# A change to a kernel

A Trainium2 kernel in Tile. Each change is traced through the code before it is run; then its result is given, and at the end why.

## The inputs

From the reference program:

~~~python
D_MODEL = 1024
BATCH = 1
SEQ = 1024
DEPTH = 1
DEC_BATCH = 8
DEC_SEQ = 1
PAST_LEN = 8192
PAGE_SIZE = 128
GLA_HEADS = 4
GLA_DK = D_MODEL // 2 // GLA_HEADS
GLA_DV = D_MODEL // GLA_HEADS
GLA_KEY_WIDTH = GLA_HEADS * GLA_DK
GLA_VAL_WIDTH = GLA_HEADS * GLA_DV
GATE_RANK = 16
GATE_TAU = 16.0
CHUNK = 64
POOL_WINDOWS = (2, 4, 8, 16)
POOL_GROUPS = 4
POOL_WIDTH = D_MODEL
POOL_GROUP_DIM = POOL_WIDTH // POOL_GROUPS
POOL_HIST = max(POOL_WINDOWS) - 1
N_MEM = 256
XA_HEADS = 4
XA_HEAD_DIM = D_MODEL // XA_HEADS
XA_WIDTH = XA_HEADS * XA_HEAD_DIM
N_BRANCH = 3
BRANCH_WIDTH = D_MODEL
EPS = 1e-6
SPLITS = (GLA_KEY_WIDTH, GLA_KEY_WIDTH, GLA_VAL_WIDTH, GLA_VAL_WIDTH, GATE_RANK,
          POOL_WIDTH, POOL_WIDTH, XA_WIDTH, XA_WIDTH, N_BRANCH * D_MODEL)
N_IN = sum(SPLITS)
kernel_name = 'gla_pool_xattn_hybrid_step'
_drawn_inputs = setup_inputs
def setup_inputs(seed: int = 0) -> dict:
    key = jax.random.key(seed)
    ks = jax.random.split(key, 24)
    f32 = jnp.float32
    nrm = lambda kk, shape, scale: jax.random.normal(kk, shape, f32) * scale
    return {
        'x_prompt': nrm(ks[0], (BATCH, SEQ, D_MODEL), 1.0),
        'x_sample': nrm(ks[1], (DEC_BATCH, DEC_SEQ, D_MODEL), 1.0),
        'mem_prompt': nrm(ks[2], (BATCH, N_MEM, D_MODEL), 1.0),
        'cache_mem_k': nrm(ks[3], (DEPTH, DEC_BATCH, N_MEM, XA_HEADS, XA_HEAD_DIM), 1.0),
        'cache_mem_v': nrm(ks[4], (DEPTH, DEC_BATCH, N_MEM, XA_HEADS, XA_HEAD_DIM), 1.0),
        'state_gla': nrm(ks[5], (DEPTH, DEC_BATCH, GLA_HEADS, GLA_DK, GLA_DV), 1.0),
        'state_pool': nrm(ks[6], (DEPTH, DEC_BATCH, POOL_HIST, POOL_WIDTH), 1.0),
        'w_in': nrm(ks[7], (DEPTH, D_MODEL, N_IN), D_MODEL ** -0.5),
        'w_a2': nrm(ks[8], (DEPTH, GATE_RANK, GLA_KEY_WIDTH), GATE_RANK ** -0.5),
        'b_a': nrm(ks[9], (DEPTH, GLA_KEY_WIDTH), 0.1),
        'gla_gain': 1.0 + nrm(ks[10], (DEPTH, GLA_VAL_WIDTH), 0.1),
        'pool_w': nrm(ks[11], (DEPTH, POOL_GROUPS, POOL_GROUP_DIM, POOL_GROUP_DIM), POOL_GROUP_DIM ** -0.5),
        'pool_scale': 1.0 + nrm(ks[12], (DEPTH, POOL_WIDTH), 0.1),
        'w_mk': nrm(ks[13], (DEPTH, D_MODEL, XA_WIDTH), D_MODEL ** -0.5),
        'w_mv': nrm(ks[14], (DEPTH, D_MODEL, XA_WIDTH), D_MODEL ** -0.5),
        'w_branch': nrm(ks[15], (DEPTH, N_BRANCH, BRANCH_WIDTH, D_MODEL), BRANCH_WIDTH ** -0.5),
        'w_out': nrm(ks[16], (DEPTH, D_MODEL, D_MODEL), D_MODEL ** -0.5),
        'norm_gain': 1.0 + nrm(ks[17], (DEPTH, D_MODEL), 0.1),
        'final_gain': 1.0 + nrm(ks[18], (D_MODEL,), 0.1),
    }
def setup_inputs(seed=0):
    import zlib
    import numpy as np
    out = dict(_drawn_inputs(seed))
    spreads = {}
    factors = {}
    for name, (base, spread) in spreads.items():
        noise = np.random.default_rng([zlib.crc32(name.encode()), seed]).standard_normal(out[name].shape)
        drawn = base * np.exp(spread * noise) if base else spread * noise
        out[name] = __import__('jax').numpy.asarray(drawn.astype(out[name].dtype))
    for name, factor in factors.items():
        out[name] = (out[name] * factor).astype(out[name].dtype)
    return out
~~~

## The kernel

This version passes the check below. Parts that the changes do not touch are left out, as marked.

~~~python
import math
from contextlib import ExitStack
import concourse.bass as bass
import concourse.tile as tile
from concourse import mybir
from concourse.masks import make_identity
from concourse._compat import with_exitstack
F32 = mybir.dt.float32
F32R = mybir.dt.float32r
I32 = mybir.dt.int32
U8 = mybir.dt.uint8
BF16 = mybir.dt.bfloat16
# ... lines 13 to 15 left out
P = 128
D = 1024
T = 1024
NS = 8
TT = T + NS
NK = D // P
NH = 4
DK = 128
DV = 256
NM = 256
EPS = 1e-6
TAU = 16.0
CH = ((0, 384), (384, 384), (768, 264))
HT = TT // 2
QT = HT // 2
CT = 256
GATE = 16
NE = 30
NR = 15
WORK_A, WORK_B = 497.6, 108.0
WINDOWS = (2, 4, 8, 16)
HIST = 15
# ... lines 38 to 44 stand in the diff
                 x_p, x_s, mem, ck, cv, st_gla, st_pool, w_in, w_a2, b_a, gla_gain,
                 pool_w, pool_scale, w_mk, w_mv, w_branch, w_out, norm_gain, final_gain,
                 y_p, y_s, o_mk, o_mv, o_gla_p, o_pool_p, o_gla_s, o_pool_s):
    nc = tc.nc
    x_p, x_s, mem = x_p[0], x_s[:, 0, :], mem[0]
    ck, cv, st_gla, st_pool = ck[0], cv[0], st_gla[0], st_pool[0]
    w_in, w_a2, b_a, gla_gain = w_in[0], w_a2[0], b_a[0], gla_gain[0]
    pool_w, pool_scale, w_mk, w_mv = pool_w[0], pool_scale[0], w_mk[0], w_mv[0]
    w_branch, w_out, norm_gain = w_branch[0], w_out[0], norm_gain[0]
    y_p, y_s = y_p[0], y_s[:, 0, :]
    o_mk, o_mv = (o[0, 0].rearrange("m h d -> m (h d)") for o in (o_mk, o_mv))
    o_gla_p, o_pool_p, o_gla_s, o_pool_s = o_gla_p[0, 0], o_pool_p[0, 0], o_gla_s[0], o_pool_s[0]
    nosync = mybir.DependencyInfo(mybir.DependencyClass.NoSync, mybir.DependencyReason.DATA)
    table = {"load": None, "others": [], "exps": [], "new": []}
    def exp_ln_table():
        load = nc.scalar.add_instruction(mybir.InstLoadActFuncSet(
            act_func_set_id=EXP_LN_SET, name=nc.get_next_instruction_name(), engine=nc.scalar.engine,
            ins=[], outs=[]))
        for i in table["others"]:
            tc.add_manual_dep(load.ins, i.ins.name, nosync, reason="table set")
        table["load"], table["others"] = load, []
    def act(out, x, func, **kw):
        i = nc.scalar.activation(out, x, func, **kw)
        if func in (AF.Sigmoid, AF.Silu):
            table["others"].append(i)
            for e in table["exps"]:
                tc.add_manual_dep(i.ins, e.ins.name, nosync, reason="table set")
        else:
            tc.add_manual_dep(i.ins, table["load"].ins.name, nosync, reason="table set")
            table["new"].append(i)
        return i
# ... lines 76 to 78 left out
    cp = ctx.enter_context(tc.tile_pool(name="cp", bufs=1))
    dr = ctx.enter_context(tc.tile_pool(name="dr", bufs=1, space=bass.MemoryType.DRAM))
    ep = ctx.enter_context(tc.tile_pool(name="ep", bufs=NE))
    wk = ctx.enter_context(tc.tile_pool(name="wk", bufs=1))
    ps = ctx.enter_context(tc.tile_pool(name="ps", bufs=1, space=bass.MemoryType.PSUM))
    ctx.enter_context(tc.manual_schedule(engines={nc.tensor.engine, nc.sync.engine}))
    def PX():
        return ps.tile([P, 512], F32, tag="px", name="px", bufs=6)
    def PZ():
        return ps.tile([P, 512], F32, tag="pz", name="pz", bufs=2)
    def shaped(t, shape):
# ... lines 90 to 93 left out
        elif len(shape) == 3:
            t = t.rearrange("p (a b c) -> p a b c", a=shape[0], b=shape[1])
        return t
    def E(shape, dt=F32, name="e"):
        return shaped(ep.tile([P, EW], dt, tag="e", name=name), shape)
    def R(shape, dt=F32, name="r"):
        return shaped(wk.tile([P, HT], dt, tag="ring", name=name, bufs=NR), shape)
    def V(shape, dt=F32, name="v"):
        return shaped(wk.tile([P, HT], dt, tag="own", name=name, bufs=4), shape)
    def WS(shape, name="ws"):
        return shaped(wk.tile([P, 512], F32, tag="ws", name=name, bufs=2), shape)
    def RAW(name):
        return wk.tile([P, 4, CT], F32, tag="raw", name=name, bufs=3)
    def W2(name, dt=F32R):
        return wk.tile([P, 4, P], dt, tag="w2", name=name, bufs=8)
    def Q(name):
        return wk.tile([P, QT], F32, tag="q", name=name, bufs=5)
    def tiny(w, name="t", bufs=7):
        return wk.tile([P, 16], F32, tag="t", name=name, bufs=bufs)[:, :w]
    ident = cp.tile([P, P], F32, name="ident")
    make_identity(nc, ident)
    smask = cp.tile([P, CT], U8, name="smask")
# ... lines 116 to 122 left out
    rows = R([P], name="rows")
    nc.vector.memset(rows, 0.0)
    def vectors():
        t = PX()
        nc.tensor.transpose(t[:, :32], rows[:32], ident[:32, :32])
        with tc.issue_after(last["r"].ins):
            nc.vector.tensor_copy(vec, t[:, :32])
    ngain, ggain, pscale, bav = vec[:, 0:8], vec[:, 8:16], vec[:, 16:24], vec[:, 24:28]
# ... lines 131 to 135 left out
    for g, w in enumerate(WINDOWS):
# ... lines 137 to 140 left out
    for g, w in enumerate(WINDOWS):
# ... lines 142 to 149 left out
    nc.vector.tensor_reduce(gm[:, 0:2], ident.rearrange("p (j e r) -> p e j r", j=4, e=2), axis=AX.XY, op=ALU.add)
    nc.vector.tensor_tensor(gm[:, 2:3], gm[:, 0:1], gm[:, 1:2], op=ALU.subtract)
    second_copy, copy_sign = gm[:, 1:2], gm[:, 2:3]
    ssq = cp.tile([P, 16], F32, name="ssq")
    nc.vector.memset(ssq, 1.0)
    smp = cp.tile([P, 32 * NS], F32, name="smp")
    brs = [cp.tile([P, NK, NS], F32, name=f"brs{n}") if n != 1 else smp[:, :NK * NS].rearrange("p (k b) -> p k b", k=NK)
           for n in range(3)]
    als = cp.tile([P, NS], F32, name="als")
    als_parts = cp.tile([P, NS], F32R, name="alsp")
    S_XQ, S_Q, S_K, S_V, S_U = 0, 8, 12, 16, 24
    def smp_of(j, n=1):
        return smp[:, NS * j:NS * (j + n)].rearrange("p (a b) -> p a b", a=n)
    def scratch(n, name, shape):
        return [dr.tile(list(shape), F32, name=f"{name}{i}") for i in range(n)]
# ... lines 165 to 171 stand in the diff
    w2_scr = scratch(NH, "w2s", (P, 2, P))
    q_scr, k_scr = (scratch(2, s, PAIR) for s in ("qsc", "ksc"))
    vt_scr = scratch(NH, "vtsc", (T, DV))
    u_scr, xq_raw = (scratch(4, s, PAIR) for s in ("usc", "xqsc"))
    mix_scr = [None if n == 0 else scratch(4, f"mixsc{n}_", (P, 2, T)) for n in range(3)]
    on_scr = scratch(NH, "onsc", (DV // 32, 32, 2, 4, 2, 64))
    m_scr = [scratch(4, f"msc{n}_", PAIR) for n in range(3)]
    br_scr = [scratch(4, f"brsc{n}_", PAIR) for n in range(3)]
    last = {}
    def split(dst_hi, dst_lo, src, scale=None):
        if scale is None:
            last["hi"] = nc.scalar.activation(dst_hi, src, AF.Copy)
            last["lo"] = nc.vector.tensor_tensor(dst_lo, src, dst_hi.bitcast(F32), op=ALU.subtract)
        else:
            nc.scalar.activation(dst_hi, src, AF.Copy, scale=scale)
            nc.vector.scalar_tensor_tensor(dst_lo, src, scale, dst_hi.bitcast(F32), op0=ALU.mult, op1=ALU.subtract)
    def split_r(src, shape, name, scale=None):
        hi, lo = R(shape, F32R, name + "h"), R(shape, F32R, name + "l")
        split(hi, lo, src, scale)
        return hi, lo
    def split_in(x, shape, name, scale=None):
        hi, lo = R(shape, F32R, name + "h"), x.bitcast(F32R)
        split(hi, lo, x, scale)
        return hi, lo
    def mm3(out, lh, ll, rh, rl, start, stop, more=False):
        nc.tensor.matmul(out, lhsT=lh, rhs=rh, start=start, stop=False, skip_group_check=more)
        nc.tensor.matmul(out, lhsT=lh, rhs=rl, start=False, stop=False, skip_group_check=more)
        nc.tensor.matmul(out, lhsT=ll, rhs=rh, start=False, stop=stop, skip_group_check=more)
    def rstd_of(ssq, inv_n, parts=P, more=None):
# ... lines 201 to 204 left out
        if more is None:
            nc.vector.tensor_scalar(v, ssq, inv_n, EPS, op0=ALU.mult, op1=ALU.add)
            act(r, v, AF.Ln)
        else:
            act(r, ssq, AF.Ln, scale=inv_n, bias=more)
            nc.vector.scalar_tensor_tensor(v, ssq, inv_n, more, op0=ALU.mult, op1=ALU.add)
        nc.vector.tensor_scalar(hv, v, -0.5, None, op0=ALU.mult)
        last["rr"] = act(r, r, AF.Exp, scale=-0.5)
        if n == 1:
            nc.vector.scalar_tensor_tensor(q, r, hv, r, op0=ALU.mult, op1=ALU.mult)
        else:
            nc.vector.tensor_tensor(q, r, r, op=ALU.mult)
            nc.vector.tensor_tensor(q, q, hv, op=ALU.mult)
        last["r"] = nc.vector.scalar_tensor_tensor(r, q, 1.5, r, op0=ALU.add, op1=ALU.mult)
        return r
    xs_t = E([D], name="xs")[:NS]
    x_t, memx = [], []
    def load_x(tb):
        x_t.append(E([D], name=f"x{tb}"))
        nc.sync.dma_start(out=x_t[tb], in_=x_p[tb * P:(tb + 1) * P, :])
    wa = R([NK, 32], name="wa")
# ... lines 226 to 228 left out
    ORDER = (2, 1, 0)
    class Pair:
        def __init__(self, src, dst, s0=None, gated=None, turned=False, branch=None):
            self.src, self.dst, self.s0, self.gated, self.raw = src, dst, s0, gated, [None, None]
            self.turned, self.branch = turned, branch
        def load(self, i, queue=nc.sync):
            raw = RAW("raw")
            queue.dma_start(out=raw, in_=self.src.rearrange("(k p) n -> p k n", p=P)[:, 4 * i:4 * i + 4])
            self.raw[i] = raw
        def operands(self):
            lo, hi = self.raw
            a11, a12, a21, a22 = lo[:, :, :P], hi[:, :, :P], lo[:, :, P:], hi[:, :, P:]
            def of(x, y, op, s=None):
                s = wk.tile([P, 4, P], F32, tag="ws", name="ws", bufs=2) if s is None else s
                nc.vector.tensor_tensor(s, x, y, op=op)
                return s
            def parts(src, name):
                h, l = W2(name + "h"), W2(name + "l")
                split(h, l, src)
                return h, l
            yield parts(a11, "a11")
            yield parts(a12, "a12")
            s1 = of(a21, a22, ALU.add)
            s2 = of(s1, a11, ALU.subtract)
            yield parts(s2, "s2")
            yield parts(s1, "s1")
            yield parts(of(a11, a21, ALU.subtract), "s3")
            yield parts(of(a12, s2, ALU.subtract, s2), "s4")
            yield parts(a22, "a22")
    def cols_of(off):
        return w_in[:, off:off + 2 * P]
    pairs = []
    for off, dst, s0, n in ((O_XQ, xq_raw, S_XQ, 4), (O_Q, q_scr, S_Q, 2), (O_K, k_scr, S_K, 2),
                            (O_V, vt_scr, S_V, 4), (O_U, u_scr, S_U, 4)):
        pairs += [Pair(cols_of(off + 2 * P * j), dst[j], s0=s0 + 2 * j, turned=off == O_V)
              for j in range(n)]
    for n in ORDER:
        pairs += [Pair(cols_of(O_M + n * D + 2 * P * j), m_scr[n][j]) for j in range(4)]
    for n, off in ((2, O_XG), (0, O_G), (1, O_PG)):
# ... lines 268 to 274 stand in the diff
    for i in range(NPAIR):
        seq += [(i, j) for j in range(1, 5)]
        if i + 1 < NPAIR:
            seq.append((i + 1, 0))
        seq += [(i, 5), (i, 6)]
    RIGHT = ("11", "21", "t2", "t1", "t3", "22", "t4")
    AHEAD = 3
    FIRST_ON_ACT = 4
    left, prep = {}, {"n": 0}
    def prepare(n):
        while prep["n"] < min(n + 1, len(seq)):
            i, j = seq[prep["n"]]
            p = pairs[i]
# ... lines 288 to 290 left out
            if (i, j) == (0, 1):
                pairs[1].load(0)
            if i + 1 < NPAIR and j in (1, 4) and i + 1 >= FIRST_ON_ACT:
                with tc.issue_after(last["hi"].ins):
                    pairs[i + 1].load(j // 4, nc.scalar)
            elif j == 4 and i + 1 < NPAIR:
                pairs[i + 1].load(1)
            elif j == 6 and i + 2 < FIRST_ON_ACT:
                pairs[i + 2].load(0)
            prep["n"] += 1
    memT, memT_done = [], []
    def mem_transposed():
        for k2 in range(NK // 2):
# ... lines 304 to 308 left out
            memT.append(R([2, NM], name="memT"))
            nc.vector.tensor_copy(memT[k2].rearrange("p j m -> p (j m)"), t)
    def mem_weights(n):
        h, o = divmod(n, 2)
        if n == 0:
            raw = [RAW("wm") for _ in range(2)]
            for i in range(2):
                nc.sync.dma_start(out=raw[i], in_=w_mk[i * 512:(i + 1) * 512, :DV].rearrange("(k p) n -> p k n", p=P))
            return [raw[i // 2][:, 2 * (i % 2):2 * (i % 2) + 2] for i in range(4)]
        raw = [R([2, DV], name="wm") for _ in range(4)]
        for i in range(4):
            nc.sync.dma_start(out=raw[i], in_=(w_mk, w_mv)[o][i * 256:(i + 1) * 256, h * DV:(h + 1) * DV]
                              .rearrange("(k p) n -> p k n", p=P))
        return raw
    def W2S(dt):
        return wk.tile([P, 2, P], dt, tag="w2s", name="w2s", bufs=1)
    gate = {}
    def gate_loads():
        for i in range(2):
            gate["w", i] = wk.tile([P, CT], F32, tag="st", name="w2r", bufs=2).rearrange("p (h n) -> p h n", h=2)
            for j in range(8):
                nc.gpsimd.dma_start(out=gate["w", i][16 * j:16 * j + GATE],
                                    in_=w_a2[:, i * CT:(i + 1) * CT].rearrange("r (h n) -> r h n", h=2))
    def gate_weights():
        for i in range(2):
            w = gate["w", i]
            hi = wk.tile([P, CT], F32R, tag="alc", name="w2h", bufs=2).rearrange("p (h n) -> p h n", h=2)
            split(hi, w.bitcast(F32R), w)
            for j, x in enumerate((hi.bitcast(F32), w)):
                for h in range(2):
                    nc.gpsimd.dma_start(out=w2_scr[2 * i + h][:, j], in_=x[:, h])
    def gate_inputs_load(i):
        for c in range(2):
            gate["al", i, c] = wk.tile([P, CT], F32, tag="st", name="alr", bufs=2)
            nc.sync.dma_start(out=gate["al", i, c], in_=al_scr[i][:, c * CT:(c + 1) * CT])
    def stacked(hi, x):
        nc.scalar.activation(hi, x, AF.Copy, scale=copy_sign)
        nc.gpsimd.tensor_scalar(x, x, second_copy, None, op0=ALU.mult)
        nc.gpsimd.tensor_tensor(hi, hi.bitcast(F32), x, op=ALU.add)
    def gate_inputs(i):
        if i == 0:
            stacked(als_parts, als)
        for c in range(2):
            hi = wk.tile([P, CT], F32R, tag="alc", name="alh", bufs=2)
            stacked(hi, gate["al", i, c])
            nc.gpsimd.dma_start(out=alp_scr[i][:, c * CT:(c + 1) * CT], in_=hi.bitcast(F32))
    def gate_step(n):
        with tc.issue_after(last["hi"].ins), tc.issue_after(last["lo"].ins):
# ... lines 357 to 370 left out
    def mem_units():
# ... lines 372 to 375 left out
        for n in range(NH):
            h, o = divmod(n, 2)
            raw = loads.pop(0)
# ... lines 379 to 411 left out
        for n, (o, k) in enumerate(steps):
            gate_step(n)
            if k == 0:
                ts = [PZ() for _ in range(2)]
# ... lines 416 to 455 left out
    def quarter_transposed(g, h, on_act):
        for k2 in range(NK // 2):
# ... lines 458 to 465 left out
            c0 = (g % 2) * 256
            dst = h[k2][:, :, c0:c0 + 256]
            if k2 in on_act:
                for j in range(2):
                    with tc.issue_after(last["rr"].ins):
                        nc.scalar.activation(dst[:, j], t[:, j * 256:(j + 1) * 256], AF.Copy,
                                             scale=ngain[:, 2 * k2 + j:2 * k2 + j + 1])
# ... lines 473 to 495 left out
        hi, lo = (E([2, HT], F32R, name=f"o{name}{k}{j}") for j in range(2))
# ... lines 497 to 502 left out
    def operand_loaded(n, name):
        r, c = int(name[0]) - 1, int(name[1]) - 1
        turn["x", name] = [loaded(br_scr[n][2 * r + k][:, c:4:2], [2, HT], "x" + name, E) for k in range(2)]
    def operand_split(v, name):
        for x in turn.pop(("x", name)):
            wide = not isinstance(x, list)
            hi = E([2, HT], F32R, name=f"v{name}h")
            lo = x.bitcast(F32R) if wide else E([2, HT], F32R, name=f"v{name}l")
            with tc.issue_after(last["hi"].ins), tc.issue_after(last["lo"].ins):
                for y, h, l in [(x, hi, lo)] if wide else [(x[q], hi[:, q], lo[:, q]) for q in range(2)]:
                    split(h, l, y)
            ops.setdefault((v, name), []).append((hi, lo))
    def difference(x, y, out, name):
        with tc.issue_after(last["lo"].ins):
# ... lines 517 to 519 left out
    def turnover(i, j):
        for at, n in TURNS.items():
            v, step = 1 + list(TURNS).index(at), (i - at, j)
            if step == (-2, 3):
                block_loaded(n, "12", R)
                block_loaded(n, "11", R)
            elif step == (-1, 0):
                block_loaded(n, "22", R)
            elif step == (-2, 6):
                block_loaded(n, "21", V)
            elif step == (-1, 1):
                difference(turn["12"], turn["11"], turn["11"], "t1")
            elif step == (-1, 2):
                difference(turn["22"], turn["12"], turn["12"], "t3")
            elif step == (-1, 3):
                difference(turn["22"], turn["11"], turn["22"], "t2")
            elif step == (-1, 4):
                difference(turn["21"], turn["22"], turn["21"], "t4")
            elif step == (-1, 5):
                operand_loaded(n, "11")
            elif step == (0, 1):
                operand_split(v, "11")
            elif step == (0, 2):
                operand_loaded(n, "21")
            elif step == (0, 3):
                operand_split(v, "t2")
            elif step == (0, 4):
                operand_split(v, "21")
            elif step == (1, 0):
                operand_split(v, "t1")
            elif step == (0, 5):
                operand_split(v, "t3")
            elif step == (0, 6):
                operand_loaded(n, "22")
            elif step == (1, 1):
                operand_split(v, "22")
            elif step == (1, 2):
                operand_split(v, "t4")
    def version(i):
        return pairs[i].branch[0] + 1 if pairs[i].branch else 0
    def product(acc, n, start):
        i, j = seq[n]
        lh, ll = left[i, j]
        for c in range(2):
            for k in range(4):
                hi, lo = ops[version(i), RIGHT[j]][k // 2]
                rh, rl = (x[:, k % 2, c * QT:(c + 1) * QT] for x in (hi, lo))
                mm3(acc[c][:, :QT], lh[:, k, :], ll[:, k, :], rh, rl, start and k == 0, k == 3, not start)
            yield c
    def run_product(n):
        i, j = seq[n]
        p = pairs[i]
        def saved(acc, c, name):
            r = Q(name)
            nc.scalar.activation(r, acc[c][:, :QT], AF.Copy)
            return r
        def piece(t, h, c):
            return t[:, h, c * QT:(c + 1) * QT]
        def diagonal(x, e):
            if e == 0:
                return x[:, 0:16].rearrange("p (a b) -> p a b", b=4)[:, 0:4:3]
            return x[:, 4:12].rearrange("p (a b) -> p a b", b=4)
        def finish(t, e):
            rows = (slice(0, 4, 3), slice(1, 3))[e]
            if p.s0 is not None:
                nc.gpsimd.tensor_copy(diagonal(smp[:, NS * p.s0:], e), t[:, :, 512:HT])
            if p.gated:
                n, g = p.gated
                for i in range(2):
# ... lines 589 to 594 stand in the diff
                    else:
                        nc.vector.tensor_tensor(t[:, i, :512], t[:, i, :512], m, op=ALU.mult)
                ss = diagonal(brs[n].rearrange("p k b -> p (k b)")[:, 2 * NS * g:], e)
                nc.vector.tensor_tensor(t[:, :, 512:HT], t[:, :, 512:HT], ss, op=ALU.mult)
            if p.branch:
                for i, sg in enumerate(p.mix[e]):
                    nc.vector.tensor_tensor(t[:, i], t[:, i], sg, op=ALU.mult)
            if p.turned:
                for i in range(2):
                    ch, hf = divmod((0, 3, 1, 2)[2 * e + i], 2)
                    r = R([512], name="vt")
                    nc.vector.transpose(r, t[:, i, :512])
                    for q in range(4):
                        c0 = ch * P + 32 * q
# ... lines 609 to 615 stand in the diff
        def mixed(e):
            if p.gated:
                n, g = p.gated
                for i in range(2):
                    ch, hf = divmod((0, 3, 1, 2)[2 * e + i], 2)
                    src = (mix_scr[n][g][:, ch, 512 * hf:512 * hf + 512] if n else
                           on_scr[g][4 * ch:4 * ch + 4, :, hf].rearrange("b r q c x -> (b r) (q c x)"))
                    p.mix[e].append(loaded(src, [512], "mix"))
        def factors(e):
            if p.branch:
                o, n, g = p.branch
                for i in range(2):
                    row = (0, 3, 1, 2)[2 * e + i]
                    p.mix[e].append(loaded(m_scr[n][g][:, row], [HT], "sg"))
        def sigmoids(e):
            if p.branch:
                for sg in p.mix[e]:
                    with tc.issue_after(last["hi"].ins):
                        act(sg, sg, AF.Sigmoid)
        if j == 0:
            p.x = [PX() for _ in range(2)]
            p.r1, p.mix = [], ([], [])
            for c in product(p.x, n, True):
                p.r1.append(saved(p.x, c, "r1"))
                yield
        elif j == 1:
            y = [PX() for _ in range(2)]
            p.e1 = E([2, HT], name="c1")
            for c in product(y, n, True):
                nc.vector.tensor_tensor(piece(p.e1, 0, c), y[c][:, :QT], p.r1[c], op=ALU.add)
# ... lines 646 to 648 left out
        elif j == 2:
            p.r2 = []
            factors(0)
            for c in product(p.x, n, False):
                p.r2.append(saved(p.x, c, "r2"))
                yield
        elif j == 3:
            p.z = [PX() for _ in range(2)]
# ... lines 657 to 659 left out
        elif j == 4:
            sigmoids(0)
            for c in product(p.x, n, False):
                r3 = saved(p.x, c, "r3")
                nc.vector.tensor_tensor(piece(p.e1, 1, c), p.z[c][:, :QT], r3, op=ALU.add)
# ... lines 665 to 668 left out
        elif j == 5:
            p.e2 = E([2, HT], name="c2")
            mixed(1)
            factors(1)
            for c in product(p.z, n, False):
                nc.vector.tensor_tensor(piece(p.e2, 0, c), p.z[c][:, :QT], p.r2[c], op=ALU.add)
# ... lines 675 to 677 left out
        else:
            sigmoids(1)
            for c in product(p.x, n, False):
                dst = piece(p.e2, 1, c)
                if p.gated:
                    act(dst, p.x[c][:, :QT], AF.Silu)
                else:
                    nc.scalar.activation(dst, p.x[c][:, :QT], AF.Copy)
# ... lines 686 to 688 left out
    def chunk_of(scr, c):
        return scr[:, c // 2:4:2, (c % 2) * CT:(c % 2 + 1) * CT]
    def mix_chunk(n, h, c):
        return mix_scr[n][h][:, :, c * CT:(c + 1) * CT]
    def loaded(src, shape, name, alloc=None):
        t = (alloc or R)(shape, name=name)
        nc.sync.dma_start(out=t, in_=src)
        return t
# ... lines 697 to 715 left out
    def cross_scores(h, c):
# ... lines 717 to 719 left out
        for j in range(2):
            for i in range(2):
                cs = slice(j * P, (j + 1) * P)
# ... lines 723 to 741 left out
    def cross_values(h, c):
# ... lines 743 to 746 left out
        for i in range(2):
            cs = slice(i * P, (i + 1) * P)
# ... lines 749 to 772 left out
    def cross_sample(h):
        sc = wk.tile([P, 16], F32, tag="sc", name="sc", bufs=2)
        for b in range(NS):
            kcs, qb = cross["kc", h, b // 2]
            kc = kcs[b % 2]
            for a in range(2):
                nc.vector.tensor_tensor_reduce(kc[:, a, :], kc[:, a, :], qb[b % 2],
                                               scale=1.0, scalar=0.0, op0=ALU.mult, op1=ALU.add,
# ... lines 781 to 808 left out
        cs = R([2, DV], name="cs")
# ... lines 810 to 899 left out
        act(z, z, AF.Exp, scale=-1.0)
# ... lines 901 to 912 left out
    def gla_gates(h, c):
# ... lines 914 to 916 left out
            nc.tensor.matmul(t[:, :CT], lhsT=gla["w2", h][:, j], rhs=alc, start=j == 0, stop=j == 1)
# ... lines 918 to 921 left out
        bl = b.rearrange("p (c e t) -> p c e t", e=2, t=64)[:, :, :, 63]
        dec = wk.tile([P, 4], F32, tag="dec", name="dec", bufs=3)
        d2 = dec.rearrange("p (c e) -> p c e", e=2)
        act(d2, bl, AF.Exp, scale=1.0 / TAU)
# ... lines 926 to 934 left out
        act(z, b, AF.Exp, scale=1.0 / TAU, bias=lnq_c)
# ... lines 936 to 939 left out
        act(z, b, AF.Exp, scale=-1.0 / TAU)
# ... lines 941 to 943 left out
        act(z, z, AF.Exp, scale=1.0 / TAU)
        nc.vector.tensor_tensor(k, k, z, op=ALU.mult)
        gla["g", h, c] = kq, kiqi, decp
    def gla_within(h, pr):
        c, cs = pr // 2, slice((pr % 2) * P, (pr % 2 + 1) * P)
        kq, kiqi, _ = gla["g", h, c]
# ... lines 950 to 960 left out
    def gla_recur(h, pr):
        c, cs = pr // 2, slice((pr % 2) * P, (pr % 2 + 1) * P)
        hi, lo = gla["w", h, pr]
        vh, vl = (x[:, pr % 2] for x in gla["vs", h, c])
        _, kiqi, decp = gla["g", h, c]
        st = gla.get(("st", h))
# ... lines 967 to 972 left out
        s2 = wk.tile([P, DV], F32, tag="st", name="st", bufs=2)
# ... lines 974 to 983 left out
        on, sq = gla["o", h, c]
# ... lines 985 to 994 left out
    def gla_out(h, c):
        on, _ = gla["o", h, c]
# ... lines 997 to 1008 left out
    def gla_sample(h):
# ... lines 1010 to 1014 left out
            nc.tensor.matmul(t[:, :NS], lhsT=gla["w2", h][:, j], rhs=als_parts, start=j == 0, stop=j == 1)
# ... lines 1016 to 1018 left out
        act(dec, m, AF.Exp, scale=1.0 / TAU)
        nc.vector.tensor_scalar(qm[:, :, 0], smp_of(S_Q + h)[:, 0], DK ** -0.5, None, op0=ALU.mult)
        yield 2
        ks = smp_of(S_K + h)[:, 0]
        def fetch(b0):
            s0 = loaded(st_gla[b0:b0 + 2, h].rearrange("b k v -> k b v"), [2, DV], "s0", V)
            vb = V([2, DV], name="vb")
            nc.sync.dma_start(out=vb, in_=v_scr[h][b0:b0 + 2].partition_broadcast(P))
            return s0, vb
# ... lines 1028 to 1107 left out
    def pool_steps():
        def group_fetch(g):
            raw = loaded(pool_w[g].rearrange("(k p) n -> p k n", p=P), [2, DV], "pwr", V)
# ... lines 1111 to 1114 left out
        for g, w in enumerate(WINDOWS):
            raw, hist = fetched
# ... lines 1117 to 1134 left out
            def rows(c):
                c0 = (c % 2) * CT
                for i in range(2):
                    u = R([HALO + CT], name="u")
                    row = 2 * i + c // 2
# ... lines 1140 to 1168 left out
            def mixed(c):
# ... lines 1170 to 1172 left out
                for i in range(2):
                    cs = slice(i * P, (i + 1) * P)
# ... lines 1175 to 1231 left out
    def emit(n, ahead=AHEAD):
        prepare(n + ahead)
        if seq[n] == (27, 0):
            streams[0].rest()
            other_table()
        elif seq[n] == (36, 0):
            streams[1].rest()
        for _ in run_product(n):
            fill()
    for a in range(2):
        memx.append(E([D], name=f"memx{a}"))
# ... lines 1243 to 1245 left out
    for n, src in ((0, norm_gain), (8, gla_gain), (16, pool_scale), (24, b_a)):
        nc.gpsimd.dma_start(out=rows[n:n + src.shape[0] // P], in_=src.rearrange("(k p) -> k p", p=P))
    small_loads()
    for tb in range(4):
        load_x(tb)
    next(memory)
    pairs[0].load(0)
    for tb in range(4, 8):
        load_x(tb)
    pairs[0].load(1)
# ... lines 1256 to 1268 left out
    ts = PZ()
    for k in range(NK):
        nc.tensor.transpose(ts[:, k * NS:(k + 1) * NS], xs_t[:, k * P:(k + 1) * P], ident[:NS, :NS])
    tss = brs[0].rearrange("p k b -> p (k b)")
    nc.vector.tensor_copy(tss, ts[:, :64])
    sample_columns(tss, 0, hA)
    operand("11", 0, hA[0])
    with tc.issue_after(last["hi"].ins), tc.issue_after(last["lo"].ins):
        prepare(0)
    with tc.issue_after(last["hi"].ins), tc.issue_after(last["lo"].ins):
        operand("11", 1, hA[1])
    next(memory)
    emit(0, 0)
    for k in range(2):
        operand("21", k, hA[k + 2])
    with tc.issue_after(last["hi"].ins), tc.issue_after(last["lo"].ins):
# ... lines 1285 to 1291 left out
    with tc.issue_after(last["al"].ins):
        nc.gpsimd.dma_start(out=o_pool_s[:, 0:HIST - 1, :], in_=st_pool[:, 1:HIST, :])
    emit(1, 0)
# ... lines 1295 to 1299 left out
    for k in range(2):
        nc.vector.tensor_tensor(hA[k], hB[k], hA[k], op=ALU.subtract)
        t2.append(E([2, HT], name="t2"))
# ... lines 1303 to 1306 left out
    for k in range(2):
        operand("t1", k, hA[k])
    emit(2, 1)
    next(memory)
    for k in range(2):
        nc.vector.tensor_tensor(hB[k], hB[k + 2], hB[k], op=ALU.subtract)
        operand("t3", k, hB[k])
    emit(3, 1)
    next(memory)
    for k in range(2):
        operand("22", k, hB[k + 2])
    emit(4)
# ... lines 1319 to 1417 stand in the diff
        for k in range(4 * g, 4 * g + 4, 2):
            w = E([2, 512], name="wos")
# ... lines 1420 to 1427 stand in the diff
    ORDERS = ((0, 1, 8, 2, 3, 4, 9, 5, 6, 7), (0, 1, 8, 2, 3, 9, 4, 5, 6, 7))
    rows_, sums = {}, {}
    def row_block(t, tb, hf, a, b, ks):
        c0 = (tb // 4) * HT + (tb % 4) * P
        for k in ks:
# ... lines 1433 to 1441 stand in the diff
            m = P if tb < 8 else NS
            if tb >= 8:
                if tb == 8:
                    ts = PX()
                for j in range(4):
                    nc.tensor.matmul(ts[32 * j:32 * j + 32], lhsT=mgs[:, 4 * (tb - 8) + j], rhs=own.pop(0),
                                     start=tb == 8, stop=tb == 9)
                if 2 * hf + tb < 11:
                    own_weights(2 * hf + tb - 7)
                if tb == 8:
                    continue
                tb = 8
            if hf == 0:
                x = (E([D], name="y") if tb < 8 else RAW("ys").rearrange("p a b -> p (a b)"))[:m]
                nc.sync.dma_start(out=x, in_=x_p[tb * P:(tb + 1) * P] if tb < 8 else x_s)
                rows_[tb], sums[tb] = x, smp[:m, 64 + 4 * tb:68 + 4 * tb]
            x, sq = rows_[tb], sums[tb]
            end = hf and tb == 7
            ends = [256, 512] if end else [512]
            if end:
                yl = RAW("yl").rearrange("p a b -> p (a b)")
                nc.vector.tensor_tensor(yl[:, :512], x[:, :512], fg[:, :512], op=ALU.mult)
            n, a = hf, 0
# ... lines 1465 to 1471 stand in the diff
                nc.scalar.activation(t[:m, :b - a], x[:, cs], AF.Square, accum_out=sq[:, n:n + 1])
                if end:
                    nc.vector.tensor_tensor(yl[:, cs], x[:, cs], fg[:, cs], op=ALU.mult)
                    if a == 0:
                        so_far = tiny(1, "sf")
                        nc.vector.tensor_tensor(so_far, sq[:, 0:1], sq[:, 1:2], op=ALU.add)
                        nc.vector.tensor_scalar(so_far, so_far, 1.0 / D, EPS, op0=ALU.mult, op1=ALU.add)
                n, a = n + 1, b
            if hf == 0:
                continue
            dst = y_p[tb * P:(tb + 1) * P] if tb < 8 else y_s
            if end:
                r = rstd_of(sq[:, 2:3], 1.0 / D, more=so_far)
                nc.vector.tensor_scalar(yl[:, :640], yl[:, :640], r, None, op0=ALU.mult)
                nc.sync.dma_start(out=dst[:, :640], in_=yl[:, :640])
                nc.scalar.activation(yl[:, 640:], yl[:, 640:], AF.Copy, scale=r)
                nc.scalar.dma_start(out=dst[:, 640:], in_=yl[:, 640:])
                continue
            nc.vector.tensor_tensor(sq[:, 0:1], sq[:, 0:1], sq[:, 1:2], op=ALU.add)
            r = rstd_of(sq[:, 0:1], 1.0 / D, m)
            for h2 in range(2):
                hs = slice(h2 * 512, (h2 + 1) * 512)
                nc.vector.scalar_tensor_tensor(x[:, hs], x[:, hs], r, fg[:m, hs], op0=ALU.mult, op1=ALU.mult)
                nc.sync.dma_start(out=dst[:, hs], in_=x[:, hs])
_INS = ['x_prompt', 'x_sample', 'mem_prompt', 'cache_mem_k', 'cache_mem_v', 'state_gla', 'state_pool',
        'w_in', 'w_a2', 'b_a', 'gla_gain', 'pool_w', 'pool_scale', 'w_mk', 'w_mv', 'w_branch', 'w_out',
# ... lines 1498 to 1502 left out
def kernel(**inputs):
# ... lines 1504 to 1510 left out
    for name in _INS:
        a = _np.ascontiguousarray(inputs[name])
        arrays[f"in_{name}_dram"] = a
        args.append(nc.dram_tensor(f"in_{name}_dram", a.shape, _mybir.dt.from_np(a.dtype), kind="ExternalInput").ap())
    for i, (shape, dtype) in enumerate(_OUTS):
        dt = _mybir.dt.from_np(_np.dtype(dtype))
        args.append(nc.dram_tensor(f"out_{i}_dram", shape, dt, kind="ExternalOutput").ap())
# ... lines 1518 to 1520 left out
    return tuple(r.results[0][f"out_{i}_dram"] for i in range(len(_OUTS)))
~~~

## The check

Each version is built for the chip and then run in the instruction-level simulator with its race detector on. The run must end, and the outputs must be finite and agree with the reference within bounds. A version can fail by a data race, a semaphore race, a deadlock, NaN or inf, wrong values, a read of memory that it has not written, or a refusal by the build. The simulator fills memory that was never written with NaN and refuses most reads of bytes that still belong to an earlier tile. Tile gives a tile its slot at its first write; tiles of one tag take their slots in the order in which the code first writes them, while other ready work may be reordered; a deadlock over slots is found when the kernel is built. The race detector takes semaphore waits and drains, with what follows from them, as order. Queue order serves between TensorE's matmuls and transposes, except in the row-tile case below; on another engine it does not order a compute instruction's write after an earlier compute instruction's read, whatever the distance. It also counts as data races, when nothing orders them, two engines on one PSUM bank and 32-partition quadrant, reads included; two matmuls from different row tiles of one tiling mode into one bank and quadrant; and two Pool instructions in which different Q7 cores both read or both write the same 16 partitions, the cores being counted from each operand's start partition. A wait on an engine's compute instruction covers its earlier compute instructions. Most reads of SBUF or PSUM bytes last written under another tensor's name are refused, padding included.

## Change 1, to the kernel above

~~~diff
--- before.py
+++ after.py
@@ -38,7 +38,7 @@
 O_Q, O_K, O_V, O_G, O_A, O_U, O_PG, O_XQ, O_XG, O_M = (
     0, 512, 1024, 2048, 3072, 3088, 4112, 5136, 6160, 7184)
 EW = 1032
-NBR = 2
+NBR = 3
 EXP_LN_SET = 6
 @with_exitstack
 def trunk_kernel(ctx: ExitStack, tc: tile.TileContext,
@@ -165,7 +165,7 @@
     PAIR = (P, 4, HT)
     xq_scr, v_scr = scratch(NH, "xqs", (NS, 256)), scratch(NH, "vs", (NS, 256))
     pt_scr = scratch(4 * NH, "pts", (8, 32, 4, 64))
-    acc_scr = [scratch(4, f"acc{n}_", PAIR) for n in range(2)]
+    acc_scr = scratch(4, "acc", PAIR)
     mkv_scr = [scratch(NH, f"mkvs{o}", (P, 2, DV)) for o in range(2)]
     al_scr = scratch(2, "als", (P, HT))
     alp_scr = scratch(2, "alps", (P, 512))
@@ -268,7 +268,7 @@
         pairs += [Pair(cols_of(off + 2 * P * j), br_scr[n][j], gated=(n, j)) for j in range(4)]
     pairs.append(pairs.pop(27))
     for o, n in enumerate(ORDER[:NBR]):
-        pairs += [Pair(w_branch[n][:, 2 * P * j:2 * P * (j + 1)], acc_scr[o][j], branch=(o, n, j)) for j in range(4)]
+        pairs += [Pair(w_branch[n][:, 2 * P * j:2 * P * (j + 1)], acc_scr[j], branch=(o, n, j)) for j in range(4)]
     NPAIR = len(pairs)
     TURNS = {39 + 4 * o: ORDER[o] for o in range(NBR)}
     seq = [(0, 0)]
@@ -589,6 +589,8 @@
                     ch, hf = divmod((0, 3, 1, 2)[2 * e + i], 2)
                     m = p.mix[e][i]
                     if n == 0:
+                        with tc.issue_after(last["hi"].ins):
+                            nc.scalar.activation(m, m, AF.Copy, scale=ggain[:, 2 * g + ch:2 * g + ch + 1])
                         x = m.rearrange("p (q w k) -> p w q k", q=4, w=4)
                         y = t[:, i, :512].rearrange("p (w q k) -> p w q k", q=4, w=4)
                         nc.vector.tensor_tensor(y, y, x, op=ALU.mult)
@@ -609,7 +611,10 @@
                         nc.gpsimd.dma_start(out=p.dst[512 * hf:512 * hf + 512, c0:c0 + 32].rearrange("(t r) c -> r t c", r=32),
                                             in_=r[32 * q:32 * q + 32].rearrange("r (t c) -> r t c", c=32))
                 return
-            nc.gpsimd.dma_start(out=p.dst[:, rows, :], in_=t)
+            if p.branch and p.branch[0]:
+                nc.gpsimd.dma_start(out=p.dst[:, rows, :], in_=t, accum_op=ALU.add)
+            else:
+                nc.gpsimd.dma_start(out=p.dst[:, rows, :], in_=t)
         def gate(t, h):
             if p.gated:
                 act(t[:, h], t[:, h], AF.Silu)
@@ -1319,99 +1324,53 @@
     for k in range(2):
         nc.vector.tensor_tensor(hA[k + 2], hA[k + 2], t2[k], op=ALU.subtract)
         operand("t4", k, hA[k + 2])
-    def branch_k(n, k):
-        hi, lo = E([2, HT], F32R, name=f"bh{n}"), E([2, HT], F32R, name=f"bl{n}")
-        for hf in range(2):
-            row = br_scr[n][k // 2][:, 2 * (k % 2) + hf]
-            raw = loaded(row[:, :512], [512], "brr")
-            split(hi[:, hf, :512], lo[:, hf, :512], raw, None if n else ggain[:, k:k + 1])
-        nc.sync.dma_start(out=brs[n][:, k].rearrange("p (h b) -> p h b", h=2),
-                          in_=br_scr[n][k // 2][:, 2 * (k % 2):2 * (k % 2) + 2, 512:HT])
-        split(hi[:, :, 512:HT], lo[:, :, 512:HT], brs[n][:, k].rearrange("p (h b) -> p h b", h=2))
-        return hi.rearrange("p h t -> p (h t)"), lo.rearrange("p h t -> p (h t)")
-    units = [(o, ORDER[o], d) for o in range(NBR, 3) for d in range(NK)]
-    inputs = {}
-    def fetch(u):
-        o, n, d = units[u]
-        raw = RAW("wbr").rearrange("p a b -> p (a b)").rearrange("p (k n) -> p k n", k=NK)
-        nc.sync.dma_start(out=raw, in_=w_branch[n][:, d * P:(d + 1) * P].rearrange("(k p) n -> p k n", p=P))
-        w = []
-        for i in range(2):
-            h, l = W2("wbh"), W2("wbl")
-            split(h, l, raw[:, 4 * i:4 * i + 4])
-            w.append((h, l))
-        sig = E([TT], name="sig")
-        nc.sync.dma_start(out=sig.rearrange("p (h t) -> p h t", h=2), in_=m_scr[n][d // 2][:, 2 * (d % 2):2 * (d % 2) + 2])
-        acc = E([TT], name="acc")
-        nc.sync.dma_start(out=acc.rearrange("p (h t) -> p h t", h=2),
-                          in_=acc_scr[o - 1][d // 2][:, 2 * (d % 2):2 * (d % 2) + 2])
-        more = [loaded(acc_scr[0][d // 2][:, 2 * (d % 2) + q], [HT], "acm") for q in range(2)] if NBR == 2 else []
-        inputs[u] = w, sig, acc, more
-    br = []
-    for n in range(5, len(seq)):
-        for _ in range({7: 2, 5: 1, 4: 1, 3: 1, 2: 1, 1: 1}.get(len(seq) - n, 0)):
-            br.append(branch_k(ORDER[NBR], len(br)))
-        if n == len(seq) - 2:
-            fetch(0)
-        emit(n)
-        turnover(*seq[n])
-    br.append(branch_k(ORDER[NBR], 7))
-    mg, late = [None] * NK, []
-    mgs = R([NK, 32], name="mgs")
-    for k in range(0, NK, 4):
-        nc.gpsimd.memset(mgs[:, k:k + 4], 0.0)
-    def mg_split(d, s):
-        hi, lo = E([TT], F32R, name=f"mg{d}h"), E([TT], F32R, name=f"mg{d}l")
-        split(hi, lo, s)
-        mg[d] = hi, lo
-        nc.gpsimd.tensor_copy(mgs[:, d, :NS].rearrange("p (h b) -> p h b", h=2),
-                              s.rearrange("p (h t) -> p h t", h=2)[:, :, 512:HT])
-    wo = {}
-    def w_out_unit(k, hf):
-        raw = loaded(w_out[k * P:(k + 1) * P, 512 * hf:512 * hf + 512], [512], "wor", WS)
+    mg, mgx, wo = {}, {}, {}
+    def merged_loaded(d):
+        mgx[d] = E([2, HT], name=f"mg{d}l")
+        nc.sync.dma_start(out=mgx[d], in_=acc_scr[d // 2][:, 2 * (d % 2):2 * (d % 2) + 2])
+    def merged_split(d):
+        x, hi = mgx[d], E([2, HT], F32R, name=f"mg{d}h")
+        with tc.issue_after(last["hi"].ins), tc.issue_after(last["lo"].ins):
+            nc.vector.tensor_copy(mgs[:, d, :NS].rearrange("p (h b) -> p h b", h=2), x[:, :, 512:HT])
+            split(hi, x.bitcast(F32R), x)
+        mg[d] = tuple(y.rearrange("p h t -> p (h t)") for y in (hi, x.bitcast(F32R)))
+    def w_out_loaded(k, hf):
+        wo[k, hf] = loaded(w_out[k * P:(k + 1) * P, 512 * hf:512 * hf + 512], [512], "wor", WS if hf else None)
+    def w_out_split(k, hf):
         if hf and k < 4:
             hi, lo = (W2("wo").rearrange("p a b -> p (a b)") for _ in range(2))
         elif hf:
             e = E([2, 512], F32R, name="woe")
             hi, lo = e[:, 0], e[:, 1]
-        elif k < 2:
-            hi, lo = V([512], F32R, "woh"), V([512], F32R, "wol")
         else:
-            hi, lo = R([512], F32R, "woh"), R([512], F32R, "wol")
-        split(hi, lo, raw)
+            hi, lo = ((V if k < 2 else R)([512], F32R, "wo") for _ in range(2))
+        with tc.issue_after(last["hi"].ins), tc.issue_after(last["lo"].ins):
+            split(hi, lo, wo[k, hf])
         wo[k, hf] = hi, lo
-    for u, (o, n, d) in enumerate(units):
-        if d == 0 and o > NBR:
-            br = [branch_k(n, k) for k in range(NK)]
-        if u + 1 < len(units):
-            fetch(u + 1)
-        w, sig, acc, more = inputs.pop(u)
-        act(sig, sig, AF.Sigmoid)
-        for q, x in enumerate(more):
-            nc.vector.tensor_tensor(acc[:, q * HT:(q + 1) * HT], acc[:, q * HT:(q + 1) * HT], x, op=ALU.add)
-        ts = [PX() for _ in CH]
-        for k in range(NK):
-            lh, ll = (x[:, k % 4, :] for x in w[k // 4])
-            for t, (c0, cw) in zip(ts, CH):
-                mm3(t[:, :cw], lh, ll, br[k][0][:, c0:c0 + cw], br[k][1][:, c0:c0 + cw], k == 0, k == NK - 1)
-        for t, (c0, cw) in zip(ts, CH):
-            cs = slice(c0, c0 + cw)
-            nc.vector.tensor_tensor(sig[:, cs], t[:, :cw], sig[:, cs], op=ALU.mult)
-            nc.vector.tensor_tensor(sig[:, cs], acc[:, cs], sig[:, cs], op=ALU.add)
-        if o < 2:
-            nc.gpsimd.dma_start(out=acc_scr[o][d // 2][:, 2 * (d % 2):2 * (d % 2) + 2],
-                                in_=sig.rearrange("p (h t) -> p h t", h=2))
-        else:
-            if d < 5:
-                mg_split(d, sig)
-            else:
-                late.append((d, sig))
-            if d >= 2:
-                w_out_unit(d - 2, 0)
-    w_out_unit(6, 0)
-    w_out_unit(7, 0)
-    for d, s in late:
-        mg_split(d, s)
+    mgs = wk.tile([P, CT], F32, tag="st", name="mgs", bufs=2).rearrange("p (k b) -> p k b", k=NK)
+    for k in range(0, NK, 4):
+        nc.gpsimd.memset(mgs[:, k:k + 4], 0.0)
+    def closing(i, j):
+        at = seq.index((i, j)) - seq.index((49, 0))
+        if 1 <= at < 9:
+            w_out_split(at - 1, 0)
+        if 0 <= at < 8:
+            w_out_loaded(at, 0)
+        if (i, j) == (50, 6):
+            merged_loaded(0)
+            merged_loaded(1)
+        elif i == 51 and j in (2, 3):
+            merged_loaded(2 * j - 2)
+            merged_loaded(2 * j - 1)
+        if i == 51 and j in (2, 3, 4):
+            merged_split(2 * j - 4)
+            merged_split(2 * j - 3)
+    for n in range(5, len(seq)):
+        emit(n)
+        turnover(*seq[n])
+        closing(*seq[n])
+    for d in range(6, NK):
+        merged_loaded(d)
     own = []
     def own_weights(i):
         hf, g = divmod(i, 2)
@@ -1420,8 +1379,15 @@
             nc.sync.dma_start(out=w, in_=w_out[k * P:(k + 2) * P, 512 * hf:512 * hf + 512].rearrange("(k p) n -> p k n", p=P))
             own.extend([w[:, 0], w[:, 1]])
     own_weights(0)
+    for k in range(2):
+        w_out_loaded(k, 1)
     for k in range(NK):
-        w_out_unit(k, 1)
+        if k == 4:
+            for d in range(6, NK):
+                merged_split(d)
+        w_out_split(k, 1)
+        if k < 6:
+            w_out_loaded(k + 2, 1)
     exp_ln_table()
     fg = RAW("fg").rearrange("p a b -> p (a b)")
     nc.sync.dma_start(out=fg, in_=final_gain.partition_broadcast(P))
@@ -1433,9 +1399,9 @@
             wh, wl = (w[:, a:b] for w in wo[k, hf])
             th, tl = (y[:, c0:c0 + P] for y in mg[k])
             mm3(t[:, :b - a], th, tl, wh, wl, k == 0, k == NK - 1)
-    begun = [PX() for _ in range(2)]
-    for ks in (range(5), range(5, NK)):
-        for tb in range(2):
+    begun = [PX() for _ in range(6)]
+    for ks in (range(6), range(6, NK)):
+        for tb in range(6):
             row_block(begun[tb], tb, 0, 0, 512, ks)
     for hf, order in enumerate(ORDERS):
         for tb in order:
@@ -1465,7 +1431,7 @@
             for b in ends:
                 t = ts if tb == 8 else begun.pop(0) if begun else PX()
                 cs = slice(512 * hf + a, 512 * hf + b)
-                if tb < 8 and (hf or tb > 1):
+                if tb < 8 and (hf or tb > 5):
                     row_block(t, tb, hf, a, b, range(NK))
                 for j in range(4 if tb == 8 else 1):
                     nc.vector.tensor_tensor(x[:, cs], t[32 * j:32 * j + m, :b - a], x[:, cs], op=ALU.add)
~~~

### Trace

1. Hunks in order.
 - `NBR = 3`: three branches become Strassen pairs.
 - `acc_scr` becomes four DRAM tiles instead of eight.
 - Branch pairs write `acc_scr[j]`.
 - `finish` for `n == 0` scales the ring tile `m` by a `ggain` column.
 - `finish` stores with `accum_op=ALU.add` when `p.branch[0]` is nonzero.
 - The block around the pair loop loses `branch_k`, `fetch`, `mg_split` and the unit loop. It gains `merged_loaded`, `merged_split`, `w_out_loaded`, `w_out_split`, `closing`, and `mgs` moved from tag "ring" to tag "st", with its memsets before the loop.
 - The second half of `w_out` is loaded two ahead through "ws".
 - `begun` takes six PSUM tiles of "px", with k ranges 0-5 and 6-7. The guard becomes `tb > 5`.

2. Pair counts. 4+2+2+4+4 = 16, plus 12 for `O_M`, plus 12 gated, gives 40. Branches take 40-43, 44-47 and 48-51, so `NPAIR` is 52. `TURNS` is {39: 2, 43: 1, 47: 0}. `version` yields 1, 2, 3 and `turnover` computes the same v. Indices agree.

3. Does accumulation hit the right rows, and is it ordered? Pair 40+j writes `p.dst[:, rows, :]`, rows (0,3) then (1,2). Pairs 44+j and 48+j add to the same rows. The Trainium skill warns that an accumulating DMA reads its destination and writes later, so an earlier one must be waited for, and that accumulate belongs to GpSimd. The line uses `nc.gpsimd`, and `acc_scr` are pool tiles whose write-after-write edges Tile tracks. Each DMA names an element once. Row is 2*ch + hf, and `merged_loaded(d)` reads rows 2*(d%2) to 2*(d%2)+1 of `acc_scr[d // 2]`, which matches.

4. Is the gain right for branch 0? The old split scaled prompt columns of chunk k by `ggain[:, k:k+1]` and left sample columns alone. The new line scales `m`, 512 prompt columns, by column 2*g + ch, with k = 2g + ch. The scale commutes with the product. The sample columns are untouched here too. Equal values.

5. When does `closing` act? `seq` runs (48,4), (49,0), (48,5), (48,6), (49,1), (49,2), (49,3), (49,4), (50,0), (49,5). So `at` is 0 at (49,0) and 8 at (49,5). Load 0 comes at 0, split 0 at 1, split 7 at 8. `merged_loaded(0)` and (1) come at (50,6), after pair 48's last store. 2 and 3 come at (51,2), needing pair 49. 4 and 5 come at (51,3), needing pair 50, whose (50,6) precedes (51,1). 6 and 7 follow the loop. Every read follows its writes in code.

6. Ring "ring", 15 slots. Splits k = 2 to 7 hold 12 tiles. At (49,5): 10 held, raw 7, two "sg" from `factors(1)`, then two new make 15. That fits. Raw 7 and the "sg" pair then go. At (50,2) two more "sg" give 14. At (50,5) the second of two waits for the multiply of (50,4), earlier work. Tag "own": splits 0 and 1 take four from (48,5) on. The last `block_loaded(n, "21", V)` comes at (45,6) and its tiles are split as "t4" at (48,2). No cycle.

7. Tag "e", 30 slots. Seven operands hold four each: 28. By (50,6), (51,0) has freed "11", leaving 24, plus `c2` of pair 50 and two merged. Each later step of pair 51 frees four and takes at most four, `c1` and `c2` aside. At the end: 16 merged, 4 "woe", 2 of `own`, 8 "y" make 30, with each `own` pair freed by its matmuls before a later one needs room. Fits.

8. PSUM. Six `begun` fill six "px" slots. Orders visit 0, 1, 8, 2, 3, 4, 9, 5, and `begun.pop(0)` returns tiles 0 to 5 in order. `ts` needs tile 0's slot, whose readers depend on `x` loaded earlier on sync. Row blocks 6 and 7 use `PX()` under `tb > 5`. Chains start at k = 0 and stop at k = 7, one bank each.

9. Tag "st", now with one more user. The line `mgs = wk.tile([P, CT], F32, tag="st", name="mgs", bufs=2)` and `nc.gpsimd.memset(mgs[:, k:k + 4], 0.0)` stand before `for n in range(5, len(seq))`. Shape 8 x 32 = 256 fits. `mgs` is next written in `merged_split` at (51,2) and last read by `lhsT=mgs[...]` in the final loop. So from its memset to the end it keeps one of two slots. Who else needs "st" meanwhile?

10. `gla_recur` has `st = gla.get(("st", h))` and then `s2 = wk.tile([P, DV], F32, tag="st", name="st", bufs=2)`. These run from `fill()` inside `emit`. They need q, k and v, which are pairs 4 to 11, hence (4,0) and later, well after n = 5. The first writes of one tag follow code order, so the `mgs` memset precedes every one of these states and one slot is left.

11. Run it for head 0. pr = 0: `s2` takes the remaining slot and becomes the state. pr = 1: `st` is that tile, live; the new `s2` needs a slot at its first write. The slot with `st` frees only after the last reader of `st`. The recurrence carries the old state, decayed, into the new one, so that reader should be the write of `s2` itself. The other slot is with `mgs`, whose last readers are matmuls behind every pair on the TensorE queue, including those needing the attention output. The cycle is: `s2` waits for `mgs`; `mgs` waits for the tail matmuls; those wait for `s2`.

12. Is that reader printed? Lines 974 to 983, with the update itself, are left out. What is printed is `st` fetched before `s2`, the same tag and name, and exactly two buffers: an alternation of old and new state. If the update took the state only from an earlier split copy, one slot would do; nothing printed suggests that.

13. Other users of "st": the two "alr" loads of `gate_inputs_load` per i. If they fall after the memset, the second would wait on the sync queue for `stacked` of the first, a delay but no cycle by itself. Their place relative to the memset is in lines left out.

14. Remaining places. "ws": loads 0 and 1, then load k+2 after split k; two slots suffice. "w2": eight tiles for k < 4, free after pair 51. `merged_split` writes `mgs` columns 0 to 7 of each 32 after the zeroing memset, so the matmul reads only written bytes. Splits in place write `x` after ScalarE has read it, and Tile orders that.

15. Weighing: arithmetic, DRAM order, PSUM, ring and "e" space all close. The one fault is the early, kernel-long hold of a "st" slot against a state recurrence that needs two. It would be met on every schedule and be found when slots are assigned at build. The forecast is a deadlock, with doubt only from the unseen update lines.

Verdict before the run: it deadlocks (chance of passing: 21 in 100).

### Result

The version deadlocked.

~~~text
DeadlockException: Deadlock detected!
Tile st_5551 (needed by I-5552, InstTensorScalarPtr from kernel.py::982) is waiting for a slot of tag 'st' (without tag= or offset=, a tile's tag is its name) of pool 'wk' (bufs=2); all of that tag's slots are held by mgs_1008, st_5383.
Tile pz_5644 (needed by I-5645, InstMatmult from kernel.py::957) is waiting for a slot of tag 'pz' (without tag= or offset=, a tile's tag is its name) of pool 'ps' (bufs=2); all of that tag's slots are held by pz_5543, pz_5594.
Tile s4h_5716 (needed by I-5718, InstActivation from kernel.py::183) is waiting for a slot of tag 'w2' of pool 'wk' (bufs=8); all of that tag's slots are held by a11h_5652, a11l_5653, s1h_5526, s1l_5527, s2h_5484, s2l_5485, s3h_5609, s3l_5610.
Tile ws_5858 (needed by I-5859, InstTensorTensor from kernel.py::243) is waiting for a slot of tag 'ws' (without tag= or offset=, a tile's tag is its name) of pool 'wk' (bufs=2); all of that tag's slots are held by ws_5482, ws_5856.
If the tiles on a line above must be live at the same time, raise bufs= for their tag or give some of them another tag.
  line 1484, in kernel: with _tile.TileContext(nc) as tc:
~~~

## Trying a fix

Steps 9 to 11 found it. The first line names it: st_5551, needed at kernel.py::982, waits while mgs_1008 and st_5383 hold both slots of tag "st". The pz, w2 and ws lines likely follow from that wait. A repair must delay the first write of mgs past the recurrences.

~~~diff
--- before.py
+++ after.py
@@ -1348,7 +1348,4 @@
             split(hi, lo, wo[k, hf])
         wo[k, hf] = hi, lo
-    mgs = wk.tile([P, CT], F32, tag="st", name="mgs", bufs=2).rearrange("p (k b) -> p k b", k=NK)
-    for k in range(0, NK, 4):
-        nc.gpsimd.memset(mgs[:, k:k + 4], 0.0)
     def closing(i, j):
         at = seq.index((i, j)) - seq.index((49, 0))
@@ -1367,4 +1364,8 @@
             merged_split(2 * j - 3)
     for n in range(5, len(seq)):
+        if seq[n] == (50, 6):
+            mgs = wk.tile([P, CT], F32, tag="st", name="mgs", bufs=2).rearrange("p (k b) -> p k b", k=NK)
+            for k in range(0, NK, 4):
+                nc.gpsimd.memset(mgs[:, k:k + 4], 0.0)
         emit(n)
         turnover(*seq[n])
~~~

The memsets now follow streams[0].rest() at (27, 0) and streams[1].rest() at (36, 0), so the states likely have both slots until they are finished. The memsets still precede the first merged_split at (51, 2). No tile or byte is added to any pool. The remaining risk is a fault hidden behind the first one, chiefly in the full tag "e", the 15 ring slots or the accumulating stores; the counts recounted from printed lines close. Chance of passing: 80 in 100.

The patched version passed the check.

The pass confirms that both memsets can wait until (50, 6), and that no slot deadlock, race or wrong value lay behind the first fault in this check; the patched version was not run on a chip. The patch cures the fault for the check and keeps every part of the change. It gives up only the early memsets. The try's sentence that a repair must delay the first write of `mgs` is too strict: a third slot for the tag, or another tag for `mgs`, would also end this wait if the memory has room for it. Neither was run. That the states are finished by the two `rest()` calls was a guess at left-out lines.

## Why change 1 failed

A tile takes its slot at its first write, and the first writes of one tag follow code order; the check states both. A slot comes back only after its tile's last access, here that of its last reader. In the earlier passing kernel `mgs` was `R([NK, 32], name="mgs")`, from tag "ring" and made after the pair loop, so the two slots of "st" stayed with the recurrence.

On a chip. The build stops while the instructions are being ordered, so no program exists and nothing reaches a chip.

The trace in hindsight. The forecast was right, and by the true cause. Steps 9 to 11 decided it: the early memset, the hold until the final loop, and two states of one tag needing two slots.

Step 13 is incomplete: it gives only the "alr" loads as other users of "st", but `gate_loads` also takes two tiles of that tag, `name="w2r"`. The message names neither as a holder, so the forecast does not change.

The recounts agree: 52 pairs, (49, 5) at 8, 15 ring tiles there, 30 of "e" at the end. The patched version keeps those lines and the PSUM order, and it passed.

Step 12 rested on left-out update lines; the first run settles it, since the older state was still held when the new one was needed. Which head and pair the two states belong to, "head 0" in step 11, is not shown by the message.

The place of the repair can be checked in printed lines. After `pairs.append(pairs.pop(27))` the gated pairs of branch 0 are 31 to 34, and `mixed` reads `on_scr` for each head there. The recurrence therefore stands before (50, 6) in the code, whichever stream carries it.

To carry over. When a long-lived tile is moved into a tag shared with a state that is rebuilt from its predecessor, count the slots from the new tile's first write to its last reader. If old and new state already use every slot, the new tile must not be live during the recurrence, or it needs a slot of its own, by one more buffer or another tag. Here its last reader stands after the recurrence, so without a further slot its first write has to come after it too.
